# RMSNorm reciprocal square root: a Newton refinement step for the trunk norms and the differential-attention sub-norm, with its scratch columns and semaphore

A Trainium2 kernel in raw Bass, reviewed for correctness before it was run.

## The reference

~~~python
import math
import numpy as np
import jax
import jax.numpy as jnp
from jax import lax
D_MODEL = 1024
BATCH = 1
SEQ = 256
DEPTH = 2
N_A_LAYERS = DEPTH // 2
N_B_LAYERS = DEPTH - N_A_LAYERS
NSA_HEADS = 16
NSA_KV_HEADS = 4
NSA_GROUP = NSA_HEADS // NSA_KV_HEADS
HEAD_DIM = 64
CMP_BLOCK = 32
CMP_STRIDE = 16
SEL_BLOCK = 64
SEL_TOP_N = 16
WINDOW = 512
PHI_HIDDEN = 256
NSA_Q_W = NSA_HEADS * HEAD_DIM
NSA_KV_W = NSA_KV_HEADS * HEAD_DIM
NSA_IN_W = NSA_Q_W + 6 * NSA_KV_W + 3 * NSA_HEADS
DIFF_HEADS = 8
DIFF_QK_DIM = 64
DIFF_V_DIM = 128
DIFF_Q_W = DIFF_HEADS * 2 * DIFF_QK_DIM
DIFF_V_W = DIFF_HEADS * DIFF_V_DIM
ROT_DIM = HEAD_DIM // 4
ROPE_THETA = 500000.0
FFN_DIM = 2752
CONV_WIDTH = 3
Q_BLOCK = 128
EPS = 1e-6
NEG = -1e30
FORCE = 1e4
kernel_name = "yoco_nsa_diffattn_convglu_trunk"
def rmsnorm(x, g):
    xf = x.astype(jnp.float32)
    y = xf * lax.rsqrt(jnp.mean(xf * xf, axis=-1, keepdims=True) + EPS)
    return (y * g.astype(jnp.float32)).astype(x.dtype)
def partial_rope(x, pos):
    half = ROT_DIM // 2
    inv = ROPE_THETA ** (-jnp.arange(half, dtype=jnp.float32) / half)
    ang = pos.astype(jnp.float32)[:, None] * inv[None, :]
    cos = jnp.cos(ang)[None, :, None, :].astype(x.dtype)
    sin = jnp.sin(ang)[None, :, None, :].astype(x.dtype)
    x1 = x[..., :half]
    x2 = x[..., half:ROT_DIM]
    return jnp.concatenate([x1 * cos - x2 * sin, x2 * cos + x1 * sin, x[..., ROT_DIM:]], axis=-1)
def masked_softmax(s, mask, axis=-1):
    s = jnp.where(mask, s.astype(jnp.float32), NEG)
    p = jax.nn.softmax(s, axis=axis)
    return jnp.where(mask, p, 0.0)
def compress(kv, pe, w1, b1, w2):
    B, S, Hk, d = kv.shape
    ch = kv.reshape(B, S // CMP_STRIDE, CMP_STRIDE, Hk, d)
    blocks = jnp.concatenate([ch[:, :-1], ch[:, 1:]], axis=2)
    blocks = blocks + pe[None, None, :, None, :]
    nc = blocks.shape[1]
    flat = blocks.transpose(0, 1, 3, 2, 4).reshape(B, nc, Hk, CMP_BLOCK * d)
    hid = jax.nn.gelu(flat @ w1 + b1)
    return hid @ w2
def nsa_mixer(h, w_in, w_out, phi_pe, phi_w1, phi_b1, phi_w2):
    B, S, _ = h.shape
    Hk, G, hd = NSA_KV_HEADS, NSA_GROUP, HEAD_DIM
    proj = h @ w_in
    q = proj[..., :NSA_Q_W].reshape(B, S, NSA_HEADS, hd)
    kv6 = proj[..., NSA_Q_W:NSA_Q_W + 6 * NSA_KV_W].reshape(B, S, 6, Hk, hd)
    kc, vc, ks, vs, kw, vw = (kv6[:, :, i] for i in range(6))
    gates = jax.nn.sigmoid(proj[..., NSA_Q_W + 6 * NSA_KV_W:].astype(jnp.float32)).astype(h.dtype)
    gates = gates.reshape(B, S, NSA_HEADS, 3)
    pos = jnp.arange(S)
    qr = partial_rope(q, pos)
    ks = partial_rope(ks, pos)
    kw = partial_rope(kw, pos)
    k_cmp = compress(kc, phi_pe[0], phi_w1[0], phi_b1[0], phi_w2[0])
    v_cmp = compress(vc, phi_pe[1], phi_w1[1], phi_b1[1], phi_w2[1])
    n_cmp = S // CMP_STRIDE - 1
    n_sel = S // SEL_BLOCK
    top_n = min(SEL_TOP_N, n_sel)
    cmp_end = jnp.arange(n_cmp) * CMP_STRIDE + CMP_BLOCK - 1
    ci = np.arange(n_cmp)[:, None]
    sj = np.arange(n_sel)[None, :]
    overlap = jnp.asarray(((ci * CMP_STRIDE < (sj + 1) * SEL_BLOCK)
                           & (ci * CMP_STRIDE + CMP_BLOCK > sj * SEL_BLOCK)).astype(np.float32))
    ks_blocks = ks.reshape(B, n_sel, SEL_BLOCK, Hk, hd).transpose(0, 3, 1, 2, 4)
    vs_blocks = vs.reshape(B, n_sel, SEL_BLOCK, Hk, hd).transpose(0, 3, 1, 2, 4)
    kw_pad = jnp.pad(kw, ((0, 0), (WINDOW, 0), (0, 0), (0, 0)))
    vw_pad = jnp.pad(vw, ((0, 0), (WINDOW, 0), (0, 0), (0, 0)))
    scale = HEAD_DIM ** -0.5
    b_ix = jnp.arange(B)[:, None, None, None]
    h_ix = jnp.arange(Hk)[None, None, :, None]
    blk = jnp.arange(n_sel)
    def block_fn(i):
        qs = i * Q_BLOCK
        t = qs + jnp.arange(Q_BLOCK)
        qb = lax.dynamic_slice_in_dim(q, qs, Q_BLOCK, axis=1).reshape(B, Q_BLOCK, Hk, G, hd)
        qrb = lax.dynamic_slice_in_dim(qr, qs, Q_BLOCK, axis=1).reshape(B, Q_BLOCK, Hk, G, hd)
        gb = lax.dynamic_slice_in_dim(gates, qs, Q_BLOCK, axis=1).reshape(B, Q_BLOCK, Hk, G, 3)
        s_c = jnp.einsum('bqkgd,bckd->bqkgc', qb, k_cmp) * scale
        m_c = cmp_end[None, :] <= t[:, None]
        p_c = masked_softmax(s_c, m_c[None, :, None, None, :])
        o_c = jnp.einsum('bqkgc,bckd->bqkgd', p_c.astype(v_cmp.dtype), v_cmp)
        imp = jnp.einsum('bqkgc,cn->bqkn', p_c, overlap)
        cur = t // SEL_BLOCK
        valid = blk[None, :] <= cur[:, None]
        forced = (blk[None, :] == 0) | (blk[None, :] == cur[:, None]) | (blk[None, :] == cur[:, None] - 1)
        imp = jnp.where(valid[None, :, None, :],
                        jnp.where(forced[None, :, None, :], FORCE, imp), NEG)
        _, idx = lax.top_k(imp, top_n)
        k_sel = ks_blocks[b_ix, h_ix, idx]
        v_sel = vs_blocks[b_ix, h_ix, idx]
        s_s = jnp.einsum('bqkgd,bqknjd->bqkgnj', qrb, k_sel) * scale
        tok = idx[..., None] * SEL_BLOCK + jnp.arange(SEL_BLOCK)
        m_s = tok <= t[None, :, None, None, None]
        p_s = masked_softmax(s_s, m_s[:, :, :, None], axis=(-2, -1))
        o_s = jnp.einsum('bqkgnj,bqknjd->bqkgd', p_s.astype(v_sel.dtype), v_sel)
        kwb = lax.dynamic_slice_in_dim(kw_pad, qs, Q_BLOCK + WINDOW, axis=1)
        vwb = lax.dynamic_slice_in_dim(vw_pad, qs, Q_BLOCK + WINDOW, axis=1)
        kpos = qs - WINDOW + jnp.arange(Q_BLOCK + WINDOW)
        m_w = (kpos[None, :] <= t[:, None]) & (kpos[None, :] > t[:, None] - WINDOW) & (kpos[None, :] >= 0)
        s_w = jnp.einsum('bqkgd,bwkd->bqkgw', qrb, kwb) * scale
        p_w = masked_softmax(s_w, m_w[None, :, None, None, :])
        o_w = jnp.einsum('bqkgw,bwkd->bqkgd', p_w.astype(vwb.dtype), vwb)
        o = gb[..., 0:1] * o_c + gb[..., 1:2] * o_s + gb[..., 2:3] * o_w
        return o.reshape(B, Q_BLOCK, NSA_Q_W)
    out = lax.map(block_fn, jnp.arange(S // Q_BLOCK))
    out = out.transpose(1, 0, 2, 3).reshape(B, S, NSA_Q_W)
    return out @ w_out
def shared_kv(x, kv_norm_g, kv_w):
    B, S, _ = x.shape
    hkv = rmsnorm(x, kv_norm_g)
    kv = hkv @ kv_w
    k = kv[..., :DIFF_Q_W].reshape(B, S, DIFF_HEADS * 2, DIFF_QK_DIM)
    k = partial_rope(k, jnp.arange(S)).reshape(B, S, DIFF_HEADS, 2, DIFF_QK_DIM)
    v = kv[..., DIFF_Q_W:].reshape(B, S, DIFF_HEADS, DIFF_V_DIM)
    return k, v
def diff_mixer(h, w_q, lam_vec, subln_g, w_out, k, v, lam_init):
    B, S, _ = h.shape
    q = (h @ w_q).reshape(B, S, DIFF_HEADS * 2, DIFF_QK_DIM)
    q = partial_rope(q, jnp.arange(S)).reshape(B, S, DIFF_HEADS, 2, DIFF_QK_DIM)
    lv = lam_vec.astype(jnp.float32)
    lam = jnp.exp(jnp.sum(lv[0] * lv[1])) - jnp.exp(jnp.sum(lv[2] * lv[3])) + lam_init
    scale = DIFF_QK_DIM ** -0.5
    kpos = jnp.arange(S)
    def block_fn(i):
        qs = i * Q_BLOCK
        t = qs + jnp.arange(Q_BLOCK)
        qb = lax.dynamic_slice_in_dim(q, qs, Q_BLOCK, axis=1)
        s = jnp.einsum('bqhcd,bkhcd->bhcqk', qb, k) * scale
        mask = kpos[None, :] <= t[:, None]
        p = masked_softmax(s, mask[None, None, None])
        a = p[:, :, 0] - lam * p[:, :, 1]
        return jnp.einsum('bhqk,bkhd->bqhd', a.astype(v.dtype), v)
    o = lax.map(block_fn, jnp.arange(S // Q_BLOCK))
    o = jnp.moveaxis(o, 0, 1).reshape(B, S, DIFF_HEADS, DIFF_V_DIM)
    o = rmsnorm(o, subln_g) * (1.0 - lam_init)
    return o.reshape(B, S, DIFF_V_W) @ w_out
def conv_glu_ffn(h, w_in, conv_w, conv_b, w_out):
    S = h.shape[1]
    u = h @ w_in
    up = jnp.pad(u, ((0, 0), (CONV_WIDTH - 1, 0), (0, 0)))
    c = conv_b
    for tap in range(CONV_WIDTH):
        c = c + up[:, tap:tap + S] * conv_w[tap]
    gate = c[..., :FFN_DIM]
    val = c[..., FFN_DIM:]
    return (jax.nn.silu(gate) * val) @ w_out
def setup_inputs(seed: int = 0) -> dict:
    key = jax.random.key(seed)
    ks = jax.random.split(key, 24)
    f32 = jnp.float32
    def nrm(k, shape, fan):
        return jax.random.normal(k, shape, f32) * (fan ** -0.5)
    def gain(k, shape):
        return 1.0 + 0.02 * jax.random.normal(k, shape, f32)
    NA, NB = N_A_LAYERS, N_B_LAYERS
    return {
        "x": jax.random.normal(ks[0], (BATCH, SEQ, D_MODEL), f32),
        "attn_norm_g": gain(ks[1], (DEPTH, D_MODEL)),
        "ffn_norm_g": gain(ks[2], (DEPTH, D_MODEL)),
        "nsa_w_in": nrm(ks[3], (NA, D_MODEL, NSA_IN_W), D_MODEL),
        "nsa_w_out": nrm(ks[4], (NA, NSA_Q_W, D_MODEL), NSA_Q_W),
        "nsa_phi_pe": 0.1 * jax.random.normal(ks[5], (NA, 2, CMP_BLOCK, HEAD_DIM), f32),
        "nsa_phi_w1": nrm(ks[6], (NA, 2, CMP_BLOCK * HEAD_DIM, PHI_HIDDEN), CMP_BLOCK * HEAD_DIM),
        "nsa_phi_b1": 0.02 * jax.random.normal(ks[7], (NA, 2, PHI_HIDDEN), f32),
        "nsa_phi_w2": nrm(ks[8], (NA, 2, PHI_HIDDEN, HEAD_DIM), PHI_HIDDEN),
        "kv_norm_g": gain(ks[9], (D_MODEL,)),
        "kv_w": nrm(ks[10], (D_MODEL, DIFF_Q_W + DIFF_V_W), D_MODEL),
        "diff_w_q": nrm(ks[11], (NB, D_MODEL, DIFF_Q_W), D_MODEL),
        "diff_lambda": 0.1 * jax.random.normal(ks[12], (NB, 4, DIFF_QK_DIM), f32),
        "diff_subln_g": gain(ks[13], (NB, DIFF_V_DIM)),
        "diff_w_out": nrm(ks[14], (NB, DIFF_V_W, D_MODEL), DIFF_V_W),
        "ffn_w_in": nrm(ks[15], (DEPTH, D_MODEL, 2 * FFN_DIM), D_MODEL),
        "ffn_conv_w": nrm(ks[16], (DEPTH, CONV_WIDTH, 2 * FFN_DIM), CONV_WIDTH),
        "ffn_conv_b": 0.02 * jax.random.normal(ks[17], (DEPTH, 2 * FFN_DIM), f32),
        "ffn_w_out": nrm(ks[18], (DEPTH, FFN_DIM, D_MODEL), FFN_DIM),
        "final_norm_g": gain(ks[19], (D_MODEL,)),
    }
def reference(x, attn_norm_g, ffn_norm_g, nsa_w_in, nsa_w_out, nsa_phi_pe, nsa_phi_w1, nsa_phi_b1,
              nsa_phi_w2, kv_norm_g, kv_w, diff_w_q, diff_lambda, diff_subln_g, diff_w_out,
              ffn_w_in, ffn_conv_w, ffn_conv_b, ffn_w_out, final_norm_g):
    k_sh = None
    v_sh = None
    for l in range(DEPTH):
        h = rmsnorm(x, attn_norm_g[l])
        if l < N_A_LAYERS:
            x = x + nsa_mixer(h, nsa_w_in[l], nsa_w_out[l], nsa_phi_pe[l], nsa_phi_w1[l],
                              nsa_phi_b1[l], nsa_phi_w2[l])
        else:
            j = l - N_A_LAYERS
            lam_init = 0.8 - 0.6 * math.exp(-0.3 * l)
            x = x + diff_mixer(h, diff_w_q[j], diff_lambda[j], diff_subln_g[j], diff_w_out[j],
                               k_sh, v_sh, lam_init)
        h = rmsnorm(x, ffn_norm_g[l])
        x = x + conv_glu_ffn(h, ffn_w_in[l], ffn_conv_w[l], ffn_conv_b[l], ffn_w_out[l])
        if l == N_A_LAYERS - 1:
            k_sh, v_sh = shared_kv(x, kv_norm_g, kv_w)
    return rmsnorm(x, final_norm_g)
_drawn_inputs = setup_inputs
def setup_inputs(seed=0):
    import zlib
    import numpy as np
    out = dict(_drawn_inputs(seed))
    spreads = {}
    factors = {'attn_norm_g': 3.997,
     'nsa_phi_b1': 5.357,
     'kv_norm_g': 4.29,
     'diff_subln_g': 22.225,
     'final_norm_g': 8.031,
     'ffn_norm_g': 2.855,
     'ffn_conv_b': 3.061}
    for name, (base, spread) in spreads.items():
        noise = np.random.default_rng([zlib.crc32(name.encode()), seed]).standard_normal(out[name].shape)
        drawn = base * np.exp(spread * noise) if base else spread * noise
        out[name] = jnp.asarray(drawn.astype(out[name].dtype))
    for name, factor in factors.items():
        out[name] = (out[name] * factor).astype(out[name].dtype)
    return out
~~~

## The kernel before

This version passed the check below.

Parts that the change does not touch are left out, as marked.

~~~python
import math
from contextlib import ExitStack
import numpy as np
import concourse.bass as bass
from concourse import mybir
F32 = mybir.dt.float32
F32R = mybir.dt.float32r
BF16 = mybir.dt.bfloat16
ALU = mybir.AluOpType
ACT = mybir.ActivationFunctionType
AX = mybir.AxisListType
P = 128
D, S = 1024, 256
TT = S // P
KT = D // P
HEADS, KVH, GROUP, HD = 16, 4, 4, 64
CMP_BLOCK, CMP_STRIDE = 32, 16
NCMP = S // CMP_STRIDE - 1
CP = NCMP + 1
PHI = 256
DH, DV = 8, 128
ROT = HD // 4
FFN = 2752
NJ = -(-FFN // P)
LAM_INIT = 0.8 - 0.6 * math.exp(-0.3)
EPS = 1e-6
NEG = -1e30
SCALE = HD ** -0.5
KV_W = KVH * HD
GROUPS = [("cmp", 2 * KV_W), ("q", 6 * HD), ("q", 5 * HD), ("q", 5 * HD + 3 * HEADS), ("k", 2 * KV_W), ("v", 2 * KV_W)]
Q_HEAD0 = [0, 0, 6, 11]
Q_HEADS = [0, 6, 5, 5]
NG = len(GROUPS)
W = 2048
WO = D
NPRM = 8
FW = W + WO + NPRM
C_A, N_A = 0, 2 * NG
C_WO, N_WO = C_A + N_A, 4
C_F0 = C_WO + N_WO
C_KV, N_KV = C_F0 + NJ, 8
C_DQ, N_DQ = C_KV + N_KV, 4
C_DO, N_DO = C_DQ + N_DQ, 4
C_F1 = C_DO + N_DO
C_END = C_F1 + NJ
N_PHI = 4
O_AG, O_FG, O_KG, O_SG = 0, 2 * KT, 4 * KT, 5 * KT
O_PE = O_SG + 1
O_W2 = O_PE + 2 * CP
O_RM = O_W2 + 2 * 2 * P
O_LAM = O_RM + 8
O_COS = O_LAM + 4 * HD
O_SIN = O_COS + TT * ROT
O_CM = O_SIN + TT * ROT
O_CV = O_CM + TT * CP
O_B1 = O_CV + TT
NCOL = O_B1 + 2 * PHI
def width_of(s):
    return 4 * GROUPS[s // 2][1] if s < N_A else W
def stage_of(s):
    return s if s < C_WO else s + N_PHI
def is_ffn(s):
    return C_F0 <= s < C_KV or C_F1 <= s < C_END
def ffn_before(s):
    return max(0, min(s - C_F0, NJ)) + max(0, min(s - C_F1, NJ))
SEMS = """x_in params_in ident_in mask_in identb_in final_in stage0_full stage1_full phi_used
in_hi in_lo in_used out_hi out_lo out_used conv_params
xT_bank xT_hi xT_lo square mean_sq root rstd scaled
proj proj_act proj_dve rope_ready rope_t1 rope_t2 rope_done gate_z gate_e gate_e1 gates_ready
pair_T pair_act pair_dve blocks_ready zero
qT_bank qT_act qT_dve kT_bank kT_act kT_dve
hid_pre hid_z hid_z2 hid_w hid_y hid_t hid_ready hidT_bank hidT_ready kcmp_bank kcmp_ready vcmp_bank vcmp_ready
cmp_scores cmp_masked cmp_max cmp_shift cmp_exp cmp_sum cmp_recip cmp_gate cmp_valid cmp_p cmpT_bank cmpT_ready
scores smax negmax probs recip factor scaled_p pT_bank pT_act pT_dve oT_bank oT_act oT_hi oT_lo
x_new u_bank conv0 gate1 val1 gate2 val2 silu prod a_hi a_lo
dk_bank dk_act dk_dve dq_bank dq_done dv_done
lam_prod lam_sum lam_exp lam_diff lam_ready
dscores dsmax dnegmax dprobs drecip dfactor dscaled dmixed dT_bank dT_ready do_bank do_sq do_ready
sub_ms sub_root sub_rstd sub_scaled oT2_bank
out_scaled out_ready stored""".split()
def build(nc, a_x, a_cols, a_ident, a_identb, a_mask, a_groups, a_phi, a_wo, a_ffn, a_kv, a_dq, a_do, a_final, a_out):
    with ExitStack() as ctx:
        def sb(name, shape, dt=F32):
            return ctx.enter_context(nc.sbuf_tensor(name, shape, dt))
        sem = {n: ctx.enter_context(nc.semaphore(n)) for n in SEMS}
        stage_full = [sem["stage0_full"], sem["stage1_full"]]
        x = sb("x", [P, TT, D])
        cols = sb("cols", [P, NCOL])
        ident = sb("ident", [P, P])
        identb = sb("identb", [P, P], BF16)
        cmask = sb("cmask", [P, P], BF16)
        stage = sb("stage", [P, 2, FW])
        win_hi = sb("win_hi", [P, 2, W], F32R)
        win_lo = sb("win_lo", [P, 2, W], F32R)
        wout_hi = sb("wout_hi", [P, 2, WO], F32R)
        wout_lo = sb("wout_lo", [P, 2, WO], F32R)
        hA_hi = sb("hA_hi", [P, KT, S], F32R)
        hA_lo = sb("hA_lo", [P, KT, S], F32R)
        hB_hi = sb("hB_hi", [P, KT, S], F32R)
        hB_lo = sb("hB_lo", [P, KT, S], F32R)
        act_hi = sb("act_hi", [P, 2, S], F32R)
        act_lo = sb("act_lo", [P, 2, S], F32R)
        prm = sb("prm", [P, 2, NPRM])
        keysT = sb("keysT", [P, 2, 2048])
        qT = sb("qT", [P, KT, S])
        qrT = sb("qrT", [P, KT, S])
        tokA = sb("tokA", [P, TT, 16, HD])
        tokB = sb("tokB", [P, TT, 16, HD])
        vals = sb("vals", [P, TT, 1024])
        arena = sb("arena", [P, 6144])
        stat = sb("stat", [P, 640])
        gates = sb("gates", [P, TT, HEADS, 3])
        rope_t = sb("rope_t", [P, 2, TT, 8, ROT])
        psA = ctx.enter_context(nc.psum_tensor("psA", [P, 4, 512], F32))
        psT = ctx.enter_context(nc.psum_tensor("psT", [P, 2, 512], F32))
        psO = ctx.enter_context(nc.psum_tensor("psO", [P, 2, 512], F32))
        free_banks = [psT[:, 0], psT[:, 1], psO[:, 0], psO[:, 1]]
        kvc = arena[:, 0:1024].rearrange("p (t c) -> p t c", t=TT)
        k_tok = arena[:, 1024:2048].rearrange("p (t h d) -> p t h d", t=TT, d=HD)
        pairs = arena[:, 2048:3072].rearrange("p (v h u) -> p v h u", v=2, h=KVH)
        blocks = arena[:, 3072:5120].rearrange("p (v m h i) -> p v m h i", v=2, m=CP, h=KVH)
        kcT = arena[:, 5120:5120 + 2 * KVH * CP].rearrange("p (e g c) -> p e g c", e=2, g=KVH)
        probs = arena[:, 0:2048].rearrange("p (s h t k) -> p s h t k", s=2, h=2, t=2)
        pT = arena[:, 2048:6144].rearrange("p (s t h q) -> p s t h q", s=2, t=4, h=4)
        aT = arena[:, 2048:3072].rearrange("p (s h b q) -> p s h b q", s=2, h=2, b=2)
        conv = arena[:, 0:1024].rearrange("p (s g q) -> p s g q", s=2, g=2)
        silu = arena[:, 1024:1536].rearrange("p (s q) -> p s q", s=2)
        prod = arena[:, 1536:2048].rearrange("p (s q) -> p s q", s=2)
        squares = arena[:, 2048:4096].rearrange("p (t c) -> p t c", t=TT)
        tokA_flat = tokA[:, :, :, :].rearrange("p t h d -> p (t h d)")
        tokB_flat = tokB[:, :, :, :].rearrange("p t h d -> p (t h d)")
        cmp_s = tokA_flat[:, 0:512].rearrange("p (t h c) -> p t h c", t=TT, h=HEADS)
        cmp_p = tokA_flat[:, 512:1024].rearrange("p (t h c) -> p t h c", t=TT, h=HEADS)
        cmp_pT = tokA_flat[:, 1024:1536].rearrange("p (t b q) -> p t b q", t=TT, b=2)
        hid = tokA_flat[:, 0:512].rearrange("p (v f) -> p v f", v=2)[0:64]
        hid_a = tokA_flat[:, 512:1024].rearrange("p (v f) -> p v f", v=2)[0:64]
        hid_b = tokA_flat[:, 1024:1536].rearrange("p (v f) -> p v f", v=2)[0:64]
        hidT = tokA_flat[:, 1536:1664].rearrange("p (t c) -> p t c", t=2)
        hidTv = tokA_flat[:, 512:1536].rearrange("p (t g r c) -> p t g r c", t=2, g=KVH, r=8)
        vcmp = tokB_flat.rearrange("p (h d) -> p h d", h=HEADS)
        xs = tokB_flat.rearrange("p (t c) -> p t c", t=TT)
        o_tok = tokB_flat.rearrange("p (t h d) -> p t h d", t=TT, h=DH)
        final_g = tokA_flat[:, 0:D]
        vals_nsa = vals[:, :, :].rearrange("p t (y g u d) -> p t y g u d", y=2, g=KVH, u=2)
        ssq = stat[:, 0:TT]
        rms = stat[:, 2:2 + TT]
        rstd = stat[:, 4:4 + TT]
        mx = stat[:, 8:72].rearrange("p (u c) -> p u c", c=4)
        nmx = stat[:, 72:136].rearrange("p (u c) -> p u c", c=4)
        den = stat[:, 136:200].rearrange("p (u c) -> p u c", c=4)
        rec = stat[:, 200:264].rearrange("p (u c) -> p u c", c=4)
        fac = stat[:, 264:328].rearrange("p (u c) -> p u c", c=4)
        cmx = stat[:, 328:360].rearrange("p (t h) -> p t h", t=TT)
        csum = stat[:, 360:392].rearrange("p (t h) -> p t h", t=TT)
        crec = stat[:, 392:424].rearrange("p (t h) -> p t h", t=TT)
        cfac = stat[:, 424:456].rearrange("p (t h) -> p t h", t=TT)
        gz = stat[:, 456:552].rearrange("p (t c) -> p t c", t=TT)
        lam2 = stat[:, 552:554]
        lame = stat[:, 554:556]
        neg_lam = stat[:, 556:557]
        sq_sub = stat[:, 560:576]
        ms_sub = stat[:, 576:592]
        rstd_sub = stat[:, 592:608]
        cosv = cols[:, O_COS:O_SIN].rearrange("p (t r) -> p t r", t=TT)
        sinv = cols[:, O_SIN:O_CM].rearrange("p (t r) -> p t r", t=TT)
        pe = cols[:, O_PE:O_W2].rearrange("p (v m) -> p v m", v=2)
        w2 = cols[:, O_W2:O_RM].rearrange("p (v t d) -> p v t d", v=2, t=2)
        rowmask = cols[:, O_RM:O_LAM]
        b1 = cols[:, O_B1:NCOL].rearrange("p (v f) -> p v f", v=2)[0:64]
        def gain(off, k):
            return cols[:, off + k:off + k + 1]
        block = ctx.enter_context(nc.Block())
        @block.sync
        def _(sp):
            for t in range(TT):
                sp.dma_start(x[:, t, :], a_x[t]).then_inc(sem["x_in"], 16)
            sp.dma_start(ident[:, :], a_ident).then_inc(sem["ident_in"], 16)
            sp.dma_start(cols[:, :], a_cols).then_inc(sem["params_in"], 16)
            def load(n, dst, src, prev_s, prev_phi):
                if prev_s is not None:
                    sp.wait_ge(sem["in_lo"], 2 * (prev_s + 1))
                    if is_ffn(prev_s):
# ... lines 183 to 227 left out
        def _(pe_):
# ... lines 229 to 236 left out
            def xT(inst, src, waits):
                for b in range(4):
                    for kk in range(2):
                        for t in range(TT):
# ... lines 241 to 243 left out
                            last = pe_.transpose(free_banks[b][:, (kk * TT + t) * P:(kk * TT + t + 1) * P],
                                                 src[:, t, k * P:(k + 1) * P], ident[:, :])
                    last.then_inc(sem["xT_bank"], 1)
            def project(s0, h_hi, h_lo, out, width, k_tiles):
                for half in range(2):
# ... lines 249 to 270 left out
            def ffn(layer, first):
# ... lines 272 to 286 left out
                def down(j, b, start, stop):
# ... lines 288 to 293 left out
                    last.then_inc(sem["out_used"], 1)
                pe_.wait_ge(sem["xT_hi"], KT * (2 if layer == 0 else 5))
                pe_.wait_ge(sem["xT_lo"], KT * (2 if layer == 0 else 5))
                up(0, 0)
                up(1, 1)
# ... lines 299 to 309 left out
            xT(0, x, wait_x)
            pe_.wait_ge(sem["xT_lo"], KT)
            pe_.wait_ge(sem["xT_hi"], KT)
            for g, (kind, width) in enumerate(GROUPS):
                if g >= 2:
# ... lines 315 to 391 left out
            UNITS = [(g, t, m2) for g in range(KVH) for t in range(TT) for m2 in range(2)]
# ... lines 393 to 454 left out
            def wait_scaled(n):
                def f(t):
                    pe_.wait_ge(sem["scaled"], TT * n)
                return f
            xT(1, xs, wait_scaled(1))
# ... lines 460 to 463 left out
            for g in range(6):
                if g == 0:
                    pe_.wait_ge(sem["xT_hi"], 3 * KT)
                    pe_.wait_ge(sem["xT_lo"], 3 * KT)
                if g == 4:
                    pe_.wait_ge(sem["xT_hi"], 4 * KT)
                    pe_.wait_ge(sem["xT_lo"], 4 * KT)
                if g >= 2:
                    pe_.wait_ge(sem["proj_act"], NG + g - 1)
# ... lines 473 to 475 left out
                if g == 3:
                    pe_.wait_ge(sem["rope_done"], 4 + 2)
                    pe_.wait_ge(sem["xT_hi"], 4 * KT)
                    pe_.wait_ge(sem["xT_lo"], 4 * KT)
                    for i in range(4):
                        for mi in range(2):
# ... lines 482 to 530 left out
            ND = DH // 2 * TT
# ... lines 532 to 551 left out
        def _(act):
# ... lines 553 to 555 left out
                if s >= 2:
                    act.wait_ge(sem["in_used"], s - 1)
                for h in range(2):
                    cs = slice(h * w // 2, (h + 1) * w // 2)
                    act.activation(win_hi[:, s % 2, cs], stage[:, n % 2, cs], ACT.Copy).then_inc(sem["in_hi"], 1)
            def h_hi(dst, off, inst, lo_done=0):
                for k in range(KT):
                    if k % 2 == 0:
                        act.wait_ge(sem["xT_bank"], 4 * inst + k // 2 + 1)
                        if lo_done:
                            act.wait_ge(sem["xT_lo"], lo_done + k + 2)
                    act.activation(dst[:, k, :], free_banks[k // 2][:, (k % 2) * S:(k % 2 + 1) * S], ACT.Copy,
                                   scale=gain(off, k)).then_inc(sem["xT_hi"], 1)
            def norm(n, wait_x):
                for t in range(TT):
                    wait_x(t)
                    act.activation(squares[:, t, :], x[:, t, :], ACT.Square, accum_out=ssq[:, t:t + 1]).then_inc(sem["square"], 1)
                act.wait_ge(sem["mean_sq"], n + 1)
                act.activation(rms, rms, ACT.Sqrt).then_inc(sem["root"], 1)
            def x_in(t):
                act.wait_ge(sem["x_in"], 16 * TT)
            def x_new(n):
                def f(t):
                    act.wait_ge(sem["x_new"], TT * n + t + 1)
                return f
            def ffn(layer, first):
                f0 = layer * NJ
                def split_in(j, b, h):
                    slot = (first + b) % 2
                    if h == 0:
                        act.wait_ge(stage_full[slot], 8 * j + (16 * (stage_of(first + b) // 2 + 1) - 8 * b))
                        act.wait_ge(sem["in_used"], j + (first - 1))
                    act.activation(win_hi[:, slot, h * W // 2:(h + 1) * W // 2], stage[:, slot, h * W // 2:(h + 1) * W // 2],
                                   ACT.Copy).then_inc(sem["in_hi"], 1)
                def split_out(j, b, wait=True):
                    slot = (first + b) % 2
                    if wait:
                        act.wait_ge(sem["out_used"], j + (f0 - 1))
                    act.activation(wout_hi[:, b, :], stage[:, slot, W:W + WO], ACT.Copy).then_inc(sem["out_hi"], 1)
                def step(j, b, nxt):
# ... lines 596 to 598 left out
                    for g in range(2):
                        if g == 1:
                            act.wait_ge(sem["in_used"], j + (first + 1))
                        act.activation(conv[:, b, g, :], (psT, psO)[g][:, b, 0:S], ACT.Identity,
                                       bias=prm[:, b, 4 * g + 3:4 * g + 4], scale=prm[:, b, 4 * g + 2:4 * g + 3]).then_inc(sem["conv0"], 1)
                    if nxt:
                        split_in(j + 1, 1 - b, 0)
# ... lines 606 to 631 left out
            for c in range(N_A):
                if c % 2:
                    g = c // 2
                    kind, width = GROUPS[g]
                    if g == 0:
                        act.wait_ge(sem["rstd"], 1)
                    act.wait_ge(sem["in_used"], c + 1)
                    for t in range(TT):
# ... lines 640 to 643 left out
                        if kind == "q":
                            nh, h0 = Q_HEADS[g], Q_HEAD0[g]
                            if g == 3:
                                act.activation(gz[:, t, :], bank[:, nh * HD:width], ACT.Copy, scale=r).then_inc(sem["gate_z"], 1)
                            last = act.activation(tokA[:, t, h0:h0 + nh, :], bank[:, 0:nh * HD].rearrange("p (h d) -> p h d", d=HD),
                                                  ACT.Copy, scale=r)
# ... lines 650 to 656 left out
                    if g == 3:
                        act.wait_ge(sem["gate_z"], 2)
                        act.activation(gz, gz, ACT.Exp, scale=-1.0).then_inc(sem["gate_e"], 1)
                if c + 2 < N_A:
                    split(c + 2)
# ... lines 662 to 678 left out
            act.wait_ge(sem["hid_y"], 1)
            act.activation(hid_b, hid_a, ACT.Tanh, scale=math.sqrt(2 / math.pi)).then_inc(sem["hid_t"], 1)
            act.wait_ge(sem["hidT_bank"], 1)
            act.activation(hidT.rearrange("p t c -> p (t c)"), psA[:, 1, 0:128], ACT.Copy, scale=0.5).then_inc(sem["hidT_ready"], 1)
            act.activation(hidTv.rearrange("p t g r c -> p (t g) r c"),
                           psA[:, 1, 128:256].rearrange("p (x c) -> p x c", c=CP).unsqueeze(2).to_broadcast([P, 2 * KVH, 8, CP]),
                           ACT.Copy, scale=0.5).then_inc(sem["hidT_ready"], 1)
            act.wait_ge(sem["kcmp_bank"], 1)
            for e in range(2):
# ... lines 688 to 691 left out
            act.wait_ge(sem["cmp_shift"], 1)
            act.activation(cmp_p, cmp_s, ACT.Exp, scale=SCALE).then_inc(sem["cmp_exp"], 1)
            def exps(u, t, pre, waits_free):
                nk = (t + 1) * P
# ... lines 696 to 705 left out
            NU = KVH * TT * 2
# ... lines 707 to 735 left out
            norm(1, x_new(0))
            act.wait_ge(sem["rstd"], 2)
            act.activation(xs[:, 1, :], x[:, 1, :], ACT.Copy, scale=rstd[:, 1:2]).then_inc(sem["scaled"], 1)
            ffn(0, C_F0)
            split(C_KV)
# ... lines 741 to 743 left out
            norm(2, x_new(1))
            act.wait_ge(sem["rstd"], 3)
            for c in range(12):
                g = c // 2
                if c % 2:
                    act.wait_ge(sem["in_used"], C_KV + c + 1)
                    for t in range(TT):
# ... lines 751 to 756 left out
                        elif t == 1:
                            last = act.activation(vals[:, t, (g - 2) * 512:(g - 1) * 512], bank, ACT.Copy, scale=r)
                    last.then_inc(sem["proj_act"], 1)
                if c == 7:
# ... lines 761 to 769 left out
            def free_diff(u):
                if u >= 2:
                    act.wait_ge(sem["dT_bank"], u - 1)
            ND = DH // 2 * TT
            def head_squares(u):
                hp, t = u // TT, u % TT
                act.wait_ge(sem["do_ready"], u + 1)
                for e in range(2):
                    h = 2 * hp + e
                    act.activation(squares[:, 1, (2 * u + e) % 8 * P:((2 * u + e) % 8 + 1) * P], o_tok[:, t, h, :], ACT.Square,
                                   accum_out=sq_sub[:, t * DH + h:t * DH + h + 1]).then_inc(sem["do_sq"], 1)
            for u in range(ND):
                exps(u, u % TT, "d", free_diff)
                if u >= 2:
                    head_squares(u - 2)
            head_squares(ND - 2)
            head_squares(ND - 1)
            act.wait_ge(sem["sub_ms"], 1)
            act.activation(ms_sub, ms_sub, ACT.Sqrt, scale=(1 - LAM_INIT) ** -2).then_inc(sem["sub_root"], 1)
            for b in range(4):
                act.wait_ge(sem["oT2_bank"], b + 1)
                act.activation(hB_hi[:, 2 * b:2 * b + 2, :].rearrange("p m q -> p (m q)"), free_banks[b], ACT.Copy,
                               scale=gain(O_SG, 0)).then_inc(sem["oT_hi"], 1)
            split(C_DO + 2)
            split(C_DO + 3)
            norm(3, x_new(2))
            act.wait_ge(sem["rstd"], 4)
            act.activation(xs[:, 1, :], x[:, 1, :], ACT.Copy, scale=rstd[:, 1:2]).then_inc(sem["scaled"], 1)
            ffn(1, C_F1)
            norm(4, x_new(3))
        @block.vector
        def _(dve):
            sub = ALU.subtract
            def split(s):
                n, w = stage_of(s), width_of(s)
                for h in range(2):
                    cs = slice(h * w // 2, (h + 1) * w // 2)
                    dve.wait_ge(sem["in_hi"], 2 * s + h + 1)
                    dve.tensor_tensor(win_lo[:, s % 2, cs], stage[:, n % 2, cs], win_hi[:, s % 2, cs].bitcast(F32), sub).then_inc(sem["in_lo"], 1)
            n_hi = [0]
            def h_lo(dst, src_hi, off, inst):
                for k in range(KT):
                    n_hi[0] += 1
                    dve.wait_ge(sem["xT_hi"], n_hi[0] + n_hi[0] % 2)
                    dve.scalar_tensor_tensor(dst[:, k, :], free_banks[k // 2][:, (k % 2) * S:(k % 2 + 1) * S], gain(off, k),
                                             src_hi[:, k, :].bitcast(F32), ALU.mult, sub).then_inc(sem["xT_lo"], 1)
            def norm(n):
                dve.wait_ge(sem["square"], TT * (n + 1))
                dve.tensor_scalar(rms, ssq, 1.0 / D, EPS, ALU.mult, ALU.add).then_inc(sem["mean_sq"], 1)
                dve.wait_ge(sem["root"], n + 1)
                dve.reciprocal(rstd, rms).then_inc(sem["rstd"], 1)
                dve.wait_ge(sem["rstd"], n + 1)
            n_rope = [0]
            def rope(src, dst, nh):
                n_rope[0] += 1
                half = ROT // 2
                t1, t2 = rope_t[:, 0, :, 0:nh, :], rope_t[:, 1, :, 0:nh, :]
                c = cosv.unsqueeze(2).to_broadcast([P, TT, nh, ROT])
                dve.tensor_tensor(t1, src[:, :, :, 0:ROT], c, ALU.mult).then_inc(sem["rope_t1"], 1)
                for a in range(2):
                    sn = sinv[:, :, a * half:(a + 1) * half].unsqueeze(2).to_broadcast([P, TT, nh, half])
                    dve.tensor_tensor(t2[:, :, :, a * half:(a + 1) * half], src[:, :, :, (1 - a) * half:(2 - a) * half], sn,
                                      ALU.mult).then_inc(sem["rope_t2"], 1)
                dve.wait_ge(sem["rope_t1"], n_rope[0])
                dve.wait_ge(sem["rope_t2"], 2 * n_rope[0])
                dve.tensor_tensor(dst[:, :, :, 0:ROT], t1, t2, ALU.add).then_inc(sem["rope_done"], 1)
                dve.wait_ge(sem["rope_done"], n_rope[0])
            def add_y(done, count):
                dve.wait_ge(sem[done], count)
                for t in range(TT):
                    dve.tensor_tensor(x[:, t, :], psA[:, 2 * t:2 * t + 2, :].rearrange("p n c -> p (n c)"), x[:, t, :], ALU.add).then_inc(sem["x_new"], 1)
            def ffn(layer, first):
                f0 = layer * NJ
# ... lines 843 to 852 left out
                def tap(j, b, g, k, wait, done):
                    wait()
                    dve.scalar_tensor_tensor(conv[:, b, g, k:S], (psT, psO)[g][:, b, 0:S - k], prm[:, b, 4 * g + 2 - k:4 * g + 3 - k],
                                             conv[:, b, g, k:S], ALU.mult, ALU.add).then_inc(sem[done], 1)
                def step(j, b, nxt):
                    tap(j, b, 0, 1, lambda: dve.wait_ge(sem["conv0"], 2 * j + (2 * f0 + 1)), "gate1")
# ... lines 859 to 864 left out
                    dve.wait_ge(sem["val2"], j + (f0 + 1))
                    dve.tensor_tensor(prod[:, b, :], silu[:, b, :], conv[:, b, 1, :], ALU.mult).then_inc(sem["prod"], 1)
                    if nxt:
                        split_in(j + 1, 1 - b, 1)
# ... lines 869 to 890 left out
            for c in range(N_A):
                g = c // 2
                kind, width = GROUPS[g]
                if c % 2:
# ... lines 895 to 906 left out
                    elif kind == "v":
                        dve.tensor_scalar(vals_nsa[:, 0, :, :, :, :].rearrange("p y g u d -> p (y g) u d"),
                                          psA[:, 2 * (g % 2), :].rearrange("p (h d) -> p h d", d=HD).unsqueeze(2).to_broadcast([P, 8, 2, HD]),
                                          rstd[:, 0:1], None, ALU.mult).then_inc(sem["proj_dve"], 1)
                    else:
                        dve.sem_inc(sem["proj_dve"], 1)
# ... lines 913 to 929 left out
                if c == 7:
                    dve.wait_ge(sem["gate_e"], 1)
                    dve.tensor_scalar(gz, gz, 1.0, None, ALU.add).then_inc(sem["gate_e1"], 1)
                    dve.wait_ge(sem["gate_e1"], 1)
                    dve.reciprocal(gates[:, :, :, :].rearrange("p t h c -> p t (h c)"), gz).then_inc(sem["gates_ready"], 1)
                if c == 9:
                    for i in range(1, 8, 2):
# ... lines 937 to 943 left out
            lam_in = cols[:, O_LAM:O_COS].rearrange("p (a b d) -> p a b d", a=2, b=2)
            dve.tensor_tensor(rope_t[:, 0, :, 0:4, :].rearrange("p a h r -> p a (h r)"), lam_in[:, :, 0, :], lam_in[:, :, 1, :], ALU.mult).then_inc(sem["lam_prod"], 1)
            dve.wait_ge(sem["lam_prod"], 1)
            dve.tensor_reduce(lam2, rope_t[:, 0, :, 0:4, :].rearrange("p a h r -> p a (h r)"), AX.X, ALU.add).then_inc(sem["lam_sum"], 2)
            dve.wait_ge(sem["phi_used"], N_PHI)
            dve.tensor_tensor(hid, psA[0:64, 0, :].rearrange("p (v f) -> p v f", v=2), b1, ALU.add).then_inc(sem["hid_z"], 1)
            dve.wait_ge(sem["hid_z"], 1)
            dve.tensor_tensor(hid_a, hid, hid, ALU.mult).then_inc(sem["hid_z2"], 1)
            dve.wait_ge(sem["hid_z2"], 1)
            dve.tensor_scalar(hid_b, hid_a, 0.044715, 1.0, ALU.mult, ALU.add).then_inc(sem["hid_w"], 1)
            dve.wait_ge(sem["hid_w"], 1)
            dve.tensor_tensor(hid_a, hid_b, hid, ALU.mult).then_inc(sem["hid_y"], 1)
            dve.wait_ge(sem["hid_t"], 1)
            dve.scalar_tensor_tensor(hid, hid_b, 1.0, hid, ALU.add, ALU.mult).then_inc(sem["hid_ready"], 1)
            dve.wait_ge(sem["vcmp_bank"], 1)
            for b in range(2):
                dve.tensor_tensor(vcmp[:, 8 * b:8 * b + 8, :].rearrange("p (g j) d -> p g j d", g=2),
                                  psA[:, 3, 2 * b * P:(2 * b + 2) * P].rearrange("p (g d) -> p g d", g=2).unsqueeze(2).to_broadcast([P, 2, 4, P]),
                                  rowmask.rearrange("p (g j) -> p g j", g=2).unsqueeze(3).to_broadcast([P, 2, 4, P]),
                                  ALU.mult).then_inc(sem["vcmp_ready"], 1)
            dve.wait_ge(sem["cmp_scores"], 1)
            for t in range(TT):
                mk = cols[:, O_CM + t * CP:O_CM + (t + 1) * CP].unsqueeze(1).unsqueeze(1).to_broadcast([P, 2, 2, CP])
                for mq in range(2):
                    for a in range(2):
                        g = 2 * mq + a
                        src = psA[:, 2 * t + mq, a * 256:(a + 1) * 256].rearrange("p (m e g c) -> p g m e c", m=2, e=2, g=KVH)[:, g]
                        dst = cmp_s[:, t, 4 * g:4 * g + 4, :].rearrange("p (m e) c -> p m e c", e=2)
                        dve.tensor_tensor(dst, src, mk, ALU.add).then_inc(sem["cmp_masked"], 1)
            dve.wait_ge(sem["cmp_masked"], 8)
            dve.tensor_reduce(cmx, cmp_s, AX.X, ALU.max).then_inc(sem["cmp_max"], 1)
# ... lines 975 to 979 left out
            def maxima(u, t, pre):
# ... lines 981 to 984 left out
                dve.wait_ge(sem[pre + "smax"], u + 1)
                dve.tensor_scalar(nmx[:, u, :], mx[:, u, :], -SCALE, None, ALU.mult).then_inc(sem[pre + "negmax"], 1)
            def reciprocals(u, pre):
                dve.wait_ge(sem[pre + "probs"], 4 * (u + 1))
                dve.reciprocal(rec[:, u, :], den[:, u, :]).then_inc(sem[pre + "recip"], 1)
                dve.wait_ge(sem[pre + "recip"], u + 1)
            NU = KVH * TT * 2
            maxima(0, 0, "")
            dve.wait_ge(sem["cmp_exp"], 1)
            dve.tensor_reduce(csum, cmp_p, AX.X, ALU.add).then_inc(sem["cmp_sum"], 1)
            dve.wait_ge(sem["cmp_sum"], 1)
            dve.reciprocal(crec, csum).then_inc(sem["cmp_recip"], 1)
            dve.wait_ge(sem["cmp_recip"], 1)
            dve.wait_ge(sem["gates_ready"], 1)
            dve.tensor_tensor(cfac, crec, gates[:, :, :, 0], ALU.mult).then_inc(sem["cmp_gate"], 1)
            dve.wait_ge(sem["cmp_gate"], 1)
            dve.tensor_tensor(cfac, cfac, cols[:, O_CV:O_CV + TT].unsqueeze(2).to_broadcast([P, TT, HEADS]), ALU.mult).then_inc(sem["cmp_valid"], 1)
            dve.wait_ge(sem["cmp_valid"], 1)
            dve.tensor_tensor(cmp_p, cmp_p, cfac.unsqueeze(3).to_broadcast(bc), ALU.mult).then_inc(sem["cmp_p"], 1)
            def oT_lo(w):
                g, t = w // TT, w % TT
# ... lines 1006 to 1011 left out
            for u in range(NU):
# ... lines 1013 to 1018 left out
                dve.tensor_tensor(fac[:, u, :].rearrange("p (e y) -> p e y", e=2), rec[:, u, :].rearrange("p (e y) -> p e y", e=2),
                                  gates[:, t, h0:h0 + 2, 1:3], ALU.mult).then_inc(sem["factor"], 1)
                dve.wait_ge(sem["factor"], u + 1)
                for e in range(2):
                    for y in range(2):
                        pr_ = probs[:, u % 2, e, y, 0:nk]
                        dve.tensor_scalar(pr_, pr_, fac[:, u, 2 * e + y:2 * e + y + 1], None, ALU.mult).then_inc(sem["scaled_p"], 1)
                if u >= 5 and u % 2 == 1:
                    oT_lo((u - 1) // 2 - 2)
# ... lines 1028 to 1036 left out
            norm(1)
            dve.tensor_scalar(xs[:, 0, :], x[:, 0, :], rstd[:, 0:1], None, ALU.mult).then_inc(sem["scaled"], 1)
            ffn(0, C_F0)
            add_y("out_used", NJ)
# ... lines 1041 to 1045 left out
            for c in range(12):
                g = c // 2
                if c % 2:
# ... lines 1049 to 1055 left out
                    else:
                        dve.tensor_scalar(vals[:, 0, (g - 2) * 512:(g - 1) * 512], psA[:, 2 * (g % 2), :], rstd[:, 0:1], None, ALU.mult).then_inc(sem["proj_dve"], 1)
                if c == 7:
                    for i in range(4):
# ... lines 1060 to 1064 left out
            dve.wait_ge(sem["lam_diff"], 1)
            dve.tensor_scalar(neg_lam, neg_lam, -LAM_INIT, None, ALU.add).then_inc(sem["lam_ready"], 1)
            dve.wait_ge(sem["lam_ready"], 1)
            ND = DH // 2 * TT
            def out_heads(u):
                hp, t = u // TT, u % TT
                dve.wait_ge(sem["do_bank"], u + 1)
                dve.tensor_copy(o_tok[:, t, 2 * hp:2 * hp + 2, :], psO[:, u % 2, 0:2 * DV].rearrange("p (h d) -> p h d", h=2)).then_inc(sem["do_ready"], 1)
            maxima(0, 0, "d")
            for u in range(ND):
# ... lines 1075 to 1079 left out
                r2 = rec[:, u, :].rearrange("p (e c) -> p e c", e=2)
                dve.tensor_scalar(fac[:, u, 0:2], r2[:, :, 1], neg_lam, None, ALU.mult).then_inc(sem["dfactor"], 1)
                dve.wait_ge(sem["dfactor"], u + 1)
                for e in range(2):
                    p1 = probs[:, u % 2, e, 1, 0:nk]
                    dve.tensor_scalar(p1, p1, fac[:, u, e:e + 1], None, ALU.mult).then_inc(sem["dscaled"], 1)
                for e in range(2):
                    p0 = probs[:, u % 2, e, 0, 0:nk]
                    dve.wait_ge(sem["dscaled"], 2 * u + e + 1)
                    dve.scalar_tensor_tensor(p0, p0, rec[:, u, 2 * e:2 * e + 1], probs[:, u % 2, e, 1, 0:nk], ALU.mult, ALU.add).then_inc(sem["dmixed"], 1)
                if u >= 2:
                    out_heads(u - 2)
                dve.wait_ge(sem["dT_bank"], u + 1)
                if u >= 2:
                    dve.wait_ge(sem["do_bank"], u - 1)
                dve.tensor_copy(aT[:, u % 2, :, 0:nb, :], psT[:, u % 2, :].rearrange("p (e b q) -> p e b q", e=2, b=2)[:, :, 0:nb, :]).then_inc(sem["dT_ready"], 1)
            out_heads(ND - 2)
            out_heads(ND - 1)
            dve.wait_ge(sem["do_sq"], 2 * ND)
            dve.tensor_scalar(ms_sub, sq_sub, 1.0 / DV, EPS, ALU.mult, ALU.add).then_inc(sem["sub_ms"], 1)
            dve.wait_ge(sem["sub_root"], 1)
            dve.reciprocal(rstd_sub, ms_sub).then_inc(sem["sub_rstd"], 1)
            dve.wait_ge(sem["sub_rstd"], 1)
            dve.wait_ge(sem["do_ready"], ND)
            for t in range(TT):
                dve.tensor_tensor(o_tok[:, t, :, :], o_tok[:, t, :, :],
                                  rstd_sub[:, t * DH:(t + 1) * DH].unsqueeze(2).to_broadcast([P, DH, DV]), ALU.mult).then_inc(sem["sub_scaled"], 1)
            for b in range(4):
                dve.wait_ge(sem["oT_hi"], 2 * KVH * TT + b + 1)
                dve.scalar_tensor_tensor(hB_lo[:, 2 * b:2 * b + 2, :].rearrange("p m q -> p (m q)"), free_banks[b], gain(O_SG, 0),
                                         hB_hi[:, 2 * b:2 * b + 2, :].rearrange("p m q -> p (m q)").bitcast(F32), ALU.mult, sub).then_inc(sem["oT_lo"], 1)
            split(C_DO + 2)
            split(C_DO + 3)
            add_y("in_used", C_DO + N_DO)
            norm(3)
            dve.tensor_scalar(xs[:, 0, :], x[:, 0, :], rstd[:, 0:1], None, ALU.mult).then_inc(sem["scaled"], 1)
            ffn(1, C_F1)
            add_y("out_used", 2 * NJ)
            norm(4)
            dve.wait_ge(sem["final_in"], 16)
            for t in range(TT):
                dve.scalar_tensor_tensor(x[:, t, :], x[:, t, :], rstd[:, t:t + 1], final_g, ALU.mult, ALU.mult).then_inc(sem["out_ready"], 1)
def _layout(i):
    f = np.float32
# ... lines 1124 to 1173 left out
def kernel(**inputs):
# ... lines 1175 to 1182 left out
    ap = {n[3:]: nc.dram_tensor(n, a.shape, mybir.dt.from_np(a.dtype), kind="ExternalInput").ap() for n, a in arrays.items()}
    out = nc.dram_tensor("out", (TT, P, D), F32, kind="ExternalOutput").ap()
# ... lines 1185 to 1189 left out
~~~

## The change

The ScalarE square root is a table approximation, and every norm in the trunk depends on it. The change keeps that root and its VectorE reciprocal as a first guess `r0`. It then applies one Newton step, `r0 * (1.5 - 0.5 * m * r0 * r0)`, on VectorE in fp32. The mean square must outlive the root, so the root gets its own columns, and `(1 - LAM_INIT)` of the sub-norm is folded into the mean square as `1 / LAM_OUT ** 2`. One shared helper, `refined_rsqrt`, and one counting semaphore, `newton`, serve all six uses.

~~~diff
--- before.py
+++ after.py
@@ -22,8 +22,9 @@
 ROT = HD // 4
 FFN = 2752
 NJ = -(-FFN // P)
 LAM_INIT = 0.8 - 0.6 * math.exp(-0.3)
+LAM_OUT = 1 - LAM_INIT
 EPS = 1e-6
 NEG = -1e30
 SCALE = HD ** -0.5
 KV_W = KVH * HD
@@ -64,9 +65,9 @@
 def ffn_before(s):
     return max(0, min(s - C_F0, NJ)) + max(0, min(s - C_F1, NJ))
 SEMS = """x_in params_in ident_in mask_in identb_in final_in stage0_full stage1_full phi_used
 in_hi in_lo in_used out_hi out_lo out_used conv_params
-xT_bank xT_hi xT_lo square mean_sq root rstd scaled
+newton xT_bank xT_hi xT_lo square mean_sq root rstd scaled
 proj proj_act proj_dve rope_ready rope_t1 rope_t2 rope_done gate_z gate_e gate_e1 gates_ready
 pair_T pair_act pair_dve blocks_ready zero
 qT_bank qT_act qT_dve kT_bank kT_act kT_dve
 hid_pre hid_z hid_z2 hid_w hid_y hid_t hid_ready hidT_bank hidT_ready kcmp_bank kcmp_ready vcmp_bank vcmp_ready
@@ -107,9 +108,9 @@
         tokA = sb("tokA", [P, TT, 16, HD])
         tokB = sb("tokB", [P, TT, 16, HD])
         vals = sb("vals", [P, TT, 1024])
         arena = sb("arena", [P, 6144])
-        stat = sb("stat", [P, 640])
+        stat = sb("stat", [P, 660])
         gates = sb("gates", [P, TT, HEADS, 3])
         rope_t = sb("rope_t", [P, 2, TT, 8, ROT])
         psA = ctx.enter_context(nc.psum_tensor("psA", [P, 4, 512], F32))
         psT = ctx.enter_context(nc.psum_tensor("psT", [P, 2, 512], F32))
@@ -142,10 +143,13 @@
         o_tok = tokB_flat.rearrange("p (t h d) -> p t h d", t=TT, h=DH)
         final_g = tokA_flat[:, 0:D]
         vals_nsa = vals[:, :, :].rearrange("p t (y g u d) -> p t y g u d", y=2, g=KVH, u=2)
         ssq = stat[:, 0:TT]
-        rms = stat[:, 2:2 + TT]
+        ms = stat[:, 2:2 + TT]
         rstd = stat[:, 4:4 + TT]
+        root = stat[:, 6:6 + TT]
+        rough = stat[:, 608:608 + TT]
+        newton = stat[:, 610:610 + TT]
         mx = stat[:, 8:72].rearrange("p (u c) -> p u c", c=4)
         nmx = stat[:, 72:136].rearrange("p (u c) -> p u c", c=4)
         den = stat[:, 136:200].rearrange("p (u c) -> p u c", c=4)
         rec = stat[:, 200:264].rearrange("p (u c) -> p u c", c=4)
@@ -160,8 +164,11 @@
         neg_lam = stat[:, 556:557]
         sq_sub = stat[:, 560:576]
         ms_sub = stat[:, 576:592]
         rstd_sub = stat[:, 592:608]
+        root_sub = stat[:, 612:628]
+        newton_sub = stat[:, 628:644]
+        rough_sub = stat[:, 644:660]
         cosv = cols[:, O_COS:O_SIN].rearrange("p (t r) -> p t r", t=TT)
         sinv = cols[:, O_SIN:O_CM].rearrange("p (t r) -> p t r", t=TT)
         pe = cols[:, O_PE:O_W2].rearrange("p (v m) -> p v m", v=2)
         w2 = cols[:, O_W2:O_RM].rearrange("p (v t d) -> p v t d", v=2, t=2)
@@ -570,9 +577,9 @@
                 for t in range(TT):
                     wait_x(t)
                     act.activation(squares[:, t, :], x[:, t, :], ACT.Square, accum_out=ssq[:, t:t + 1]).then_inc(sem["square"], 1)
                 act.wait_ge(sem["mean_sq"], n + 1)
-                act.activation(rms, rms, ACT.Sqrt).then_inc(sem["root"], 1)
+                act.activation(root, ms, ACT.Sqrt).then_inc(sem["root"], 1)
             def x_in(t):
                 act.wait_ge(sem["x_in"], 16 * TT)
             def x_new(n):
                 def f(t):
@@ -784,9 +791,9 @@
                     head_squares(u - 2)
             head_squares(ND - 2)
             head_squares(ND - 1)
             act.wait_ge(sem["sub_ms"], 1)
-            act.activation(ms_sub, ms_sub, ACT.Sqrt, scale=(1 - LAM_INIT) ** -2).then_inc(sem["sub_root"], 1)
+            act.activation(root_sub, ms_sub, ACT.Sqrt).then_inc(sem["sub_root"], 1)
             for b in range(4):
                 act.wait_ge(sem["oT2_bank"], b + 1)
                 act.activation(hB_hi[:, 2 * b:2 * b + 2, :].rearrange("p m q -> p (m q)"), free_banks[b], ACT.Copy,
                                scale=gain(O_SG, 0)).then_inc(sem["oT_hi"], 1)
@@ -806,20 +813,30 @@
                     cs = slice(h * w // 2, (h + 1) * w // 2)
                     dve.wait_ge(sem["in_hi"], 2 * s + h + 1)
                     dve.tensor_tensor(win_lo[:, s % 2, cs], stage[:, n % 2, cs], win_hi[:, s % 2, cs].bitcast(F32), sub).then_inc(sem["in_lo"], 1)
             n_hi = [0]
+            n_newton = [0]
             def h_lo(dst, src_hi, off, inst):
                 for k in range(KT):
                     n_hi[0] += 1
                     dve.wait_ge(sem["xT_hi"], n_hi[0] + n_hi[0] % 2)
                     dve.scalar_tensor_tensor(dst[:, k, :], free_banks[k // 2][:, (k % 2) * S:(k % 2 + 1) * S], gain(off, k),
                                              src_hi[:, k, :].bitcast(F32), ALU.mult, sub).then_inc(sem["xT_lo"], 1)
             def norm(n):
                 dve.wait_ge(sem["square"], TT * (n + 1))
-                dve.tensor_scalar(rms, ssq, 1.0 / D, EPS, ALU.mult, ALU.add).then_inc(sem["mean_sq"], 1)
-                dve.wait_ge(sem["root"], n + 1)
-                dve.reciprocal(rstd, rms).then_inc(sem["rstd"], 1)
+                dve.tensor_scalar(ms, ssq, 1.0 / D, EPS, ALU.mult, ALU.add).then_inc(sem["mean_sq"], 1)
+                refined_rsqrt(n, ms, root, rough, newton, rstd, "root", "rstd")
                 dve.wait_ge(sem["rstd"], n + 1)
+            def refined_rsqrt(n, m, root_, r0, t, out, root_sem, out_sem):
+                dve.wait_ge(sem[root_sem], n + 1)
+                dve.reciprocal(r0, root_).then_inc(sem["newton"], 1)
+                n_newton[0] += 3
+                dve.wait_ge(sem["newton"], n_newton[0] - 2)
+                dve.scalar_tensor_tensor(t, r0, -0.5, r0, ALU.mult, ALU.mult).then_inc(sem["newton"], 1)
+                dve.wait_ge(sem["newton"], n_newton[0] - 1)
+                dve.tensor_tensor(t, t, m, ALU.mult).then_inc(sem["newton"], 1)
+                dve.wait_ge(sem["newton"], n_newton[0])
+                dve.scalar_tensor_tensor(out, t, 1.5, r0, ALU.add, ALU.mult).then_inc(sem[out_sem], 1)
             n_rope = [0]
             def rope(src, dst, nh):
                 n_rope[0] += 1
                 half = ROT // 2
@@ -1095,11 +1112,10 @@
                 dve.tensor_copy(aT[:, u % 2, :, 0:nb, :], psT[:, u % 2, :].rearrange("p (e b q) -> p e b q", e=2, b=2)[:, :, 0:nb, :]).then_inc(sem["dT_ready"], 1)
             out_heads(ND - 2)
             out_heads(ND - 1)
             dve.wait_ge(sem["do_sq"], 2 * ND)
-            dve.tensor_scalar(ms_sub, sq_sub, 1.0 / DV, EPS, ALU.mult, ALU.add).then_inc(sem["sub_ms"], 1)
-            dve.wait_ge(sem["sub_root"], 1)
-            dve.reciprocal(rstd_sub, ms_sub).then_inc(sem["sub_rstd"], 1)
+            dve.tensor_scalar(ms_sub, sq_sub, 1.0 / (DV * LAM_OUT ** 2), EPS / LAM_OUT ** 2, ALU.mult, ALU.add).then_inc(sem["sub_ms"], 1)
+            refined_rsqrt(0, ms_sub, root_sub, rough_sub, newton_sub, rstd_sub, "sub_root", "sub_rstd")
             dve.wait_ge(sem["sub_rstd"], 1)
             dve.wait_ge(sem["do_ready"], ND)
             for t in range(TT):
                 dve.tensor_tensor(o_tok[:, t, :, :], o_tok[:, t, :, :],
~~~

## The check

The check is the build for the chip, then a run in the instruction-level simulator with its race detector on. The run must end, and the outputs must be finite and agree with the reference within bounds. The ways it can end:

A. it passes
B. a data race: two accesses to the same memory (SBUF, PSUM or DRAM) that nothing orders, a PSUM bank conflict among them
C. a semaphore race: a wait that different increments can meet, or an increment or clear that is not ordered with a wait and can change what the wait sees
D. deadlock or hang: instructions wait on each other for ever, whether the build finds the cycle, the simulator stops, or the run times out
E. NaN or inf turns up in an output or on the way
F. wrong values: finite, but they differ from the reference by more than the check allows
G. a read of memory that was never written or still holds another tile's data, or an access out of bounds
H. the build refuses the kernel: no space, an operand or instruction that the hardware rules do not allow, or a check of the builder such as low-precision accumulation
I. the chip stops the program with an error

## The review, before the run

**Space, the tightest resource.** `stat` grows from 640 to 660 columns, and SBUF was already almost full.
- Per partition, the large tensors are `stage` 24640 bytes, `win_*` 32768, `wout_*` 16384, the four `h` buffers 32768, `arena` 24576, `keysT` 16384, `qT` with `qrT` 16384, and `tokA`, `tokB` and `vals` 24576.
- Adding `x` 8192, `cols` 1459*4 = 5836, `act_*` 4096, `rope_t` 2048, `stat` 2640 and the small ones gives 212764 bytes.
- With each tensor rounded up to 32 bytes the total is 212800.
- The Trainium skill's SBUF page gives about 208 KiB usable, which is 212992 bytes. That leaves 192 bytes for builder constants. It fits, narrowly.

**Column overlap.** `root` takes 6:8, which lies between `rstd` 4:6 and `mx` 8:72. `rough` 608:610, `newton` 610:612, `root_sub` 612:628, `newton_sub` 628:644 and `rough_sub` 644:660 follow `rstd_sub` 592:608. They are disjoint and end exactly at 660.

**Semaphore count.** The list goes from 128 to 129 names, against 256 in hardware.

**`newton` counts.** Each call makes three increments, and `n_newton` rises by 3 just after the reciprocal is issued.
- The waits are therefore 1, 2, 3 in the first call and 4, 5, 6 in the second. The sub-norm is the fourth call, with 10, 11, 12, and the last call ends at 18.
- Program order on VectorE is norm 0, 1, 2, sub, 3, 4, the order in which Python traces the calls.
- Every increment is waited on before the next instruction that increments, so no wait can be met by another increment. The last instruction signals `out_sem` instead.

**Read after write within VectorE.** `r0`, then `t`, then `t * m`, then the output are each separated by a `newton` wait. The second read of `ms` follows its VectorE write through `mean_sq`, the ScalarE root and `root`. In the sub-norm the chain is `sub_ms`, then `sub_root`. Both are ordered transitively.

**Reuse across norms.**
- `ms`: the ScalarE read finishes before `root`, which VectorE waits on. The VectorE read finishes before the third `newton` wait. The next write comes after both.
- `root`: ScalarE rewrites it only after the next `mean_sq`, which VectorE signals after waiting for the reciprocal that read the old root.
- `rough` and `newton`: their last reader is the output instruction, and `dve.wait_ge(sem["rstd"], n + 1)` covers it.
- `rstd`: the write comes later than before, behind the same waits. Its single increment per norm keeps the waits of 1 to 4 on ScalarE valid.
- `ssq`: ScalarE's next squares still follow `mean_sq`.
- The sub-norm buffers are used once.

**Deadlock.** ScalarE waits on `mean_sq` or `sub_ms`, both sent before VectorE waits on the root. With `n` = 0 the helper waits `sub_root` >= 1, which matches its one increment. No new cross-engine edge points backwards.

**Operands and shapes.** `scalar_tensor_tensor` with a float immediate is already used for `hid`. All operands are fp32 SBUF over 128 partitions, of widths 2 and 16. In-place `tensor_tensor(t, t, m)` has identical input and output patterns. `refined_rsqrt` is defined after `norm` but before any call. No shown line still uses the removed name `rms`.

**Initialisation.** Both `ssq` columns and all sixteen `sq_sub` columns are written before use: `square` >= 2(n+1), and `do_sq` >= 2*ND = 16. Each scratch column is fully written before it is read.

**Numerics.** `t` = -0.5*r0*r0*m is close to -0.5, so the output is close to r0*(1.5 - 0.5). The sign is right. For the sub-norm, m = (sq/DV + EPS)/LAM_OUT², so 1/sqrt(m) = LAM_OUT/sqrt(mean + EPS), equal to the old scaled form. LAM_OUT is about 0.644. EPS keeps m positive, so no division by zero arises. The step can only tighten the result.

**Least trust:** the SBUF total, with under 200 bytes spare.

Chances: A 89%, B 2%, C 1%, D 1%, E 1%, F 2%, G 0.5%, H 3%, I 0.5%.

Forecast: A.

## The result

The version passed the check.

## Why

The pass shows that the whole version builds, orders its accesses and stays within the bounds. No run with a part removed is shown, so each slip named below was not run.

**VectorE reading its own results.** After the reciprocal, which reads ScalarE's root, each step of `refined_rsqrt` reads what the step before wrote. The Trainium skill's page "VectorE: DVE Perf Modes" says that the drain after an instruction does not make such a read safe without a semaphore. Here `newton` separates the steps. `n_newton[0] += 3` runs once per call, so the first call waits for 1, 2 and 3 and the next for 4, 5 and 6. Had the count restarted in every call, the second call's waits would already be met, and `r0` and `t` would be read with nothing ordering them after their writes.

**Mean square kept alive.** The last product needs the mean square: `dve.tensor_tensor(t, t, m, ALU.mult)`. ScalarE now writes `act.activation(root, ms, ACT.Sqrt)` into columns of its own. Left in place as before, `m` would hold the root. The result would be `r0 * (1.5 - 0.5 / root)`, finite but wrong unless the root is 1. No separate VectorE wait on `mean_sq` is needed: ScalarE waits for it before the root, and VectorE waits for the root.

**Reuse by the next norm.** The next write of `ms` comes after ScalarE's read, through `root`. It also comes after VectorE's read, through the last `newton` wait. `rough` and `newton` are free once `dve.wait_ge(sem["rstd"], n + 1)` passes. ScalarE rewrites `root` only after the next `mean_sq`, and VectorE signals that after its reciprocal of the old root has finished. The final instruction signals `out_sem`, so `rstd` still rises by one per norm and ScalarE's waits of 1 to 4 on it keep their meaning.

**The sub-norm factor.** `LAM_OUT` is about 0.6445. The old code scaled inside the square root on ScalarE; the new code puts `1 / LAM_OUT ** 2` into `ms_sub` and drops that scale. Both edits are needed together. With the scale kept on ScalarE as well, the guess would be 0.6445 times the right value. One step would lift it to 0.6445 * (1.5 - 0.5 * 0.4154), about 0.833 of the right value.

**Sign.** `t` carries -0.5 from the immediate, so `t + 1.5` is near 1. A relative error e in `r0` leaves about 1.5 * e * e, before the roundings of the step itself.

**Columns and space.** The new slices end at 660, the new width of `stat`. `root` takes the unused columns 6 and 7. The added 80 bytes bring the SBUF total to 212764 bytes per partition by count, before padding. The build accepted it. The exact limit of the builder and its own use of space are not shown.

**Not settled.** The result does not say how much the refinement improves the norms, or whether the earlier form was near the bound. The VectorE calls `norm(0)` and `norm(2)` lie in lines left out. The `newton` counter does not depend on them, because it advances as calls are traced.

## On a chip

The skill's page "ScalarE: Activation LUTs" gives `Sqrt` a loose generation budget of 65536 ULP and a measured maximum of 58 ULP on [1, 2). At 58 ULP the part of the root's error that one Newton step leaves should be below fp32 rounding. The step's own fp32 roundings remain, and the accuracy over this kernel's range of mean squares on a chip is shown by nothing here.

## The review in hindsight

The forecast was right. The deciding step was the count of `newton`: three increments per call, waits of 1, 2, 3 and then 4, 5, 6, and each increment waited for before the next is issued. With that, the reads of `ms` traced through `mean_sq` and `root` closed the ordering, and the `LAM_OUT` algebra closed the values.

The SBUF sum was also worth doing, since a build refusal was the likeliest other end. The sizes add up to the stated 212764 bytes from the printed shapes. The padding to 32 bytes and the 208 KiB limit were taken as the builder's rules; the pass agrees with them but does not prove them.

One small flaw: the order "norm 0, 1, 2, sub, 3, 4" on VectorE was stated as read, though two of those calls are in lines left out. The conclusion did not need it. The claim that the step "can only tighten the result" was also too strong: the step adds fp32 roundings of its own, so it need not improve a guess that is already within rounding.

## What to carry to other kernels

When an in-place step becomes a first guess to be refined, check that the original input survives until its last read, and then who may overwrite it in the next round. Put a wait or an explicit drain between each step on VectorE and a later step that reads its result, and make a shared semaphore's thresholds grow with every call. When a constant moves from one instruction into another, confirm that it has left the first. Where SBUF is nearly full, add up the bytes even for a few new columns.
